# A change to a kernel

A Trainium2 kernel in raw Bass. Each change is traced through the code before it is run; then its result is given, and at the end why.

## The inputs

From the reference program:

~~~python
D_MODEL = 2048
BATCH = 1
SEQ = 256
DEPTH = 2
N_MEM = 256
HEAD_DIM = 128
MEM_HEADS = 4
MEM_WIDTH = MEM_HEADS * HEAD_DIM
LRU_WIDTH = D_MODEL - MEM_WIDTH
LRU_BLOCKS = LRU_WIDTH // HEAD_DIM
CONV_WIDTH = 4
LRU_C = 8.0
DIL_GROUPS = ((128, 1), (512, 4), (2048, 16))
DIL_WIDTH = D_MODEL - MEM_WIDTH
DIL_HEADS = DIL_WIDTH // HEAD_DIM
HEADS_PER_GROUP = DIL_HEADS // len(DIL_GROUPS)
D_FF = -(-8 * D_MODEL // (3 * 256)) * 256
Q_BLOCK = 128
N_A = DEPTH // 2
N_B = DEPTH - N_A
RMS_EPS = 1e-6
NEG_INF = -1e30
kernel_name = "yoco_rglru_dilated_swa_hybrid"
_drawn_inputs = setup_inputs
def setup_inputs(seed: int = 0) -> dict:
    key = jax.random.key(seed)
    keys = iter(jax.random.split(key, 64))
    f32 = jnp.float32
    D = D_MODEL
    def nrm(shape, scale):
        return jax.random.normal(next(keys), shape, f32) * scale
    def gain(shape):
        return 1.0 + nrm(shape, 0.05)
    a0 = jax.random.uniform(next(keys), (N_A, LRU_WIDTH), f32, 0.9, 0.999)
    sig_l = a0 ** (1.0 / LRU_C)
    lam = jnp.log(sig_l) - jnp.log1p(-sig_l)
    return {
        "x": nrm((BATCH, SEQ, D), 1.0),
        "mem": nrm((BATCH, N_MEM, D), 1.0),
        "mem_norm_g": gain((D,)),
        "a_pre_mix_g": gain((N_A, D)),
        "a_post_mix_g": gain((N_A, D)),
        "a_pre_ffn_g": gain((N_A, D)),
        "a_post_ffn_g": gain((N_A, D)),
        "a_w_in": nrm((N_A, D, 2 * LRU_WIDTH + MEM_WIDTH), D ** -0.5),
        "a_conv_w": nrm((N_A, CONV_WIDTH, LRU_WIDTH), CONV_WIDTH ** -0.5),
        "a_conv_b": nrm((N_A, LRU_WIDTH), 0.02),
        "a_gate_a_w": nrm((N_A, LRU_BLOCKS, HEAD_DIM, HEAD_DIM), HEAD_DIM ** -0.5),
        "a_gate_a_b": nrm((N_A, LRU_WIDTH), 0.1),
        "a_gate_x_w": nrm((N_A, LRU_BLOCKS, HEAD_DIM, HEAD_DIM), HEAD_DIM ** -0.5),
        "a_gate_x_b": nrm((N_A, LRU_WIDTH), 0.1),
        "a_lambda": lam,
        "a_w_mem_kv": nrm((N_A, D, 2 * MEM_WIDTH), D ** -0.5),
        "a_w_out": nrm((N_A, LRU_WIDTH + MEM_WIDTH, D), (LRU_WIDTH + MEM_WIDTH) ** -0.5),
        "a_w_ffn_in": nrm((N_A, D, 2 * D_FF), D ** -0.5),
        "a_w_ffn_out": nrm((N_A, D_FF, D), D_FF ** -0.5),
        "kv_norm_g": gain((D,)),
        "w_kv_shared": nrm((D, 2 * DIL_WIDTH), D ** -0.5),
        "b_pre_mix_g": gain((N_B, D)),
        "b_post_mix_g": gain((N_B, D)),
        "b_pre_ffn_g": gain((N_B, D)),
        "b_post_ffn_g": gain((N_B, D)),
        "b_w_in": nrm((N_B, D, DIL_WIDTH + MEM_WIDTH), D ** -0.5),
        "b_w_mem_kv": nrm((N_B, D, 2 * MEM_WIDTH), D ** -0.5),
        "b_w_out": nrm((N_B, DIL_WIDTH + MEM_WIDTH, D), (DIL_WIDTH + MEM_WIDTH) ** -0.5),
        "b_w_ffn_in": nrm((N_B, D, 2 * D_FF), D ** -0.5),
        "b_w_ffn_out": nrm((N_B, D_FF, D), D_FF ** -0.5),
    }
def setup_inputs(seed=0):
    import zlib
    import numpy as np
    out = dict(_drawn_inputs(seed))
    spreads = {}
    factors = {'mem_norm_g': 3.181, 'a_gate_a_b': 2.701, 'a_gate_x_b': 3.347, 'kv_norm_g': 7.348}
    for name, (base, spread) in spreads.items():
        noise = np.random.default_rng([zlib.crc32(name.encode()), seed]).standard_normal(out[name].shape)
        drawn = base * np.exp(spread * noise) if base else spread * noise
        out[name] = __import__('jax').numpy.asarray(drawn.astype(out[name].dtype))
    for name, factor in factors.items():
        out[name] = (out[name] * factor).astype(out[name].dtype)
    return out
~~~

## The kernel

This version passes the check below. Parts that the changes do not touch are left out, as marked.

~~~python
from contextlib import ExitStack
import concourse.bass as bass
import numpy as np
from concourse import mybir
F32 = mybir.dt.float32
F32R = mybir.dt.float32r
ALU = mybir.AluOpType
ACT = mybir.ActivationFunctionType
AX = mybir.AxisListType
P = 128
D = 2048
SEQ = 256
N_MEM = 256
TT = SEQ // P
KT = D // P
# ... lines 16 to 19 left out
D_FF = 5632
FKT = D_FF // P
COLS = 512
FT = COLS // P
UK = 2
UNIT = UK * COLS
RING = 4
CU = KT // UK
FCU = FKT // UK
EPS = 1e-6
SCALE = float(P) ** -0.5
# ... lines 31 to 35 left out
ORDER_A = [12, 13, 14, 15] + list(range(12))
# ... lines 37 to 45 left out
UNIT0, CHUNK0 = {}, {}
# ... lines 47 to 52 left out
class Sems:
    def __init__(self, sem):
# ... lines 55 to 58 left out
        self.post_g_in = sem("post_g_in")
        self.out_stored = sem("out_stored")
# ... lines 61 to 68 stand in the diff
        self.rstd_ready = sem("rstd_ready")
        self.diag_ready = sem("diag_ready")
        self.spread_done = sem("spread_done")
        self.spread_ready = sem("spread_ready")
        self.h_new = sem("h_new")
        self.hn_ready = sem("hn_ready")
        self.tp_ready = sem("tp_ready")
        self.xhi_ready = sem("xhi_ready")
        self.xT_ready = sem("xT_ready")
# ... lines 78 to 118 left out
def units_by(c):
    for name, chunks, units in STAGES:
# ... lines 121 to 128 stand in the diff
        def sb(name, shape, dt=F32):
            return ctx.enter_context(nc.sbuf_tensor(name, shape, dt))
        S = Sems(lambda name: ctx.enter_context(nc.semaphore(name)))
        landed = [ctx.enter_context(nc.semaphore(f"landed{s}")) for s in range(RING)]
# ... lines 133 to 136 left out
        piece = sb("piece", [P, 2, TT * COLS])
        kv_B = sb("kv_B", [P, 2, HEADS_M * N_MEM])
        ident = sb("identity", [P, P])
# ... lines 140 to 142 left out
        gain = sb("gain", [P, 6, KT])
# ... lines 144 to 147 left out
        x_at = (nc.sbuf_base + 31) // 32 * 32
        sb("area", [P, (x_size + m_size) // 4])
        m_at = x_at + x_size
        def at(name, shape, offset, dt=F32):
            return nc.alloc_sbuf_tensor_at(name, shape, dt, offset=offset)
# ... lines 153 to 159 stand in the diff
        d_lo = at("d_lo", [P, HEADS_D, SEQ], x_at + 12288, F32R)
        mix_hi = at("mix_hi", [P, KT, SEQ], m_at, F32R)
        mix_lo = at("mix_lo", [P, KT, SEQ], m_at + half, F32R)
# ... lines 163 to 172 left out
        v_D = at("v_D", [P, TT, HEADS_D * P], o + 12288)
        q_D = at("q_D", [P, HEADS_D, SEQ], o + 24576)
        far = at("far", [P, GROUPS, 2 * P], o + 36864)
# ... lines 176 to 182 stand in the diff
            "p (a b) -> p a b", a=2)
        kv_flat = kv_B[:].rearrange("p a b -> p (a b)")
        small = piece[:].rearrange("p a b -> p (a b)")
# ... lines 186 to 190 left out
        gemm_ps = [ctx.enter_context(nc.psum_tensor(f"gemm_ps{i}", [P, 1024], F32)) for i in range(2)]
        side_ps = [ctx.enter_context(nc.psum_tensor(f"side_ps{i}", [P, 1024], F32)) for i in range(2)]
# ... lines 193 to 200 stand in the diff
            return st[:, 2 * n:2 * n + 2]
        def rstd(n):
            return st[:, 10 + 2 * n:12 + 2 * n]
        def y_ssq(layer_stage):
            return st[:, 32:40]
        def y_rstd():
            return st[:, 40:42]
        mx, nmx, zz, rz = st[:, 44:46], st[:, 46:48], st[:, 48:50], st[:, 50:52]
        tiny, one, scrap1 = st[:, 60:61], st[:, 61:62], st[:, 62:63]
        mem_in = [ctx.enter_context(nc.semaphore(f"mem_in{q}")) for q in range(4)]
# ... lines 211 to 216 left out
        def dil_pt_ps(g):
            return (side_ps[1][:, 512:896], side_ps[0][:, 0:384], side_ps[1][:, 0:384])[g]
        def dil_o_ps(g):
# ... lines 220 to 229 stand in the diff
                    sp.dma_start(raw[:, s, :], stream[bass.ds(i * RING + s, 1)].rearrange("a p n -> (a p) n")
# ... lines 231 to 237 stand in the diff
        def _(pool):
# ... lines 239 to 244 stand in the diff
                pool.dma_start(token_buffers(name)[1][:], post_g[n:n + 1, :].to_broadcast([P, D])
                               ).then_inc(S.post_g_in, 16)
                if name == "ffn_outA":
                    pool.wait_ge(S.unit_used, UNIT0["qmB"])
# ... lines 249 to 260 stand in the diff
                            end = last and k == UK - 1 and part == 2
                            if feature:
                                mm = pe.matmul(acc[:, t * SEQ:(t + 1) * SEQ], w_part[:, slot, w], a_part,
                                               start=begin and t % 2 == 0, stop=end, skip_group_check=True)
# ... lines 265 to 313 stand in the diff
                    pe.wait_ge(S.ones_set, 1)
                k = (0, None, 1, 2, 3)[n]
                pe.wait_ge(S.diag_ready, k + 1)
                for t in range(TT):
                    mm = pe.matmul(side_ps[0][:, t * P:(t + 1) * P], ones[:], diag[:, t, :], start=True, stop=True)
                mm.then_inc(S.spread_done, 1)
            def mem_head(layer, head, step):
# ... lines 321 to 323 left out
                if step == 0:
# ... lines 325 to 330 left out
                    for t in range(TT):
                        mm = pe.matmul(ps[:, t * N_MEM:(t + 1) * N_MEM], q[:, head, t * P:(t + 1) * P],
# ... lines 333 to 383 left out
            def dil_values(i):
# ... lines 385 to 388 left out
                for g in range(GROUPS):
# ... lines 390 to 392 left out
                    for k in range(2):
                        mm = pe.matmul(dil_o_ps(g)[:, P:SEQ], v_D[:, k, v], pt[:, (1 + k) * P:(2 + k) * P],
                                       start=k == 0, stop=k == 1)
                    mm.then_inc(S.dil_o, 1)
            def pair_of(c):
                return c % 2
# ... lines 399 to 401 left out
            x_acts, m_acts, mid_acts = tiles_of(xT_hi, xT_lo), tiles_of(mix_hi, mix_lo), tiles_of(mid_hi, mid_lo)
# ... lines 403 to 406 left out
            for c in range(4):
                def after(u, c=c):
# ... lines 409 to 416 stand in the diff
            pe.wait_ge(S.xT_ready, TURN0[2])
            chunk(u0, c0, u0, pair_of(c0), True, x_acts, k_all)
            for c in range(len(XG)):
                def after(u, c=c):
                    n = CU * c + u
# ... lines 422 to 430 stand in the diff
            def wait_mix_A(u):
                if u == 0:
                    pe.wait_ge(S.m_ready, HEADS_M)
                elif u % 2 == 0:
                    pe.wait_ge(S.y_ready, u // 2)
            for c in range(4):
                u0, c0 = UNIT0["outA"] + CU * c, CHUNK0["outA"] + c
                chunk(u0, c0, u0, pair_of(c0), False, m_acts, ORDER_A, before=wait_mix_A if c == 0 else None)
            def ffn(layer, norm):
                name = "ffn_in" + layer
                u0, c0 = UNIT0[name], CHUNK0[name]
                chunk(u0, c0, u0, pair_of(c0), True, x_acts, k_all, before=turns(norm))
                spread_rstd(norm)
# ... lines 444 to 448 left out
                u0, c0 = UNIT0[name], CHUNK0[name]
# ... lines 450 to 452 left out
                        pe.wait_ge(S.mid_lo_done, first_pair + u // 2 + 1)
                with pe.Fori(0, 2) as i:
                    for c in range(2):
                        chunk(i * (2 * FCU) + (u0 + FCU * c), i * 2 + (c0 + c), u0 + FCU * c, pair_of(c0 + c), False,
                              mid_acts, list(range(FKT)), before=wait_mid if c == 0 else None)
            ffn("A", 2)
            u0, c0 = UNIT0["qmB"], CHUNK0["qmB"]
            chunk(u0, c0, u0, pair_of(c0), True, x_acts, k_all, before=turns(3))
            spread_rstd(3)
            pe.wait_ge(S.xT_ready, TURN0[4])
            for c in range(9):
                def after(u, c=c):
# ... lines 465 to 473 left out
                u0, c0 = UNIT0["kB"] + CU * c, CHUNK0["kB"] + c
# ... lines 475 to 480 left out
            def last_trios(u):
                n = 9 * CU + u
                if n in DIL_O:
                    dil_values(DIL_O.index(n))
            for c in range(4):
                u0, c0 = UNIT0["outB"] + CU * c, CHUNK0["outB"] + c
                chunk(u0, c0, u0, pair_of(c0), False, mix_B, ORDER_B, before=wait_mix_B if c == 0 else None,
                      after=last_trios if c == 0 else None)
            ffn("B", 4)
        @block.scalar
        def _(act):
            def split(n, slot, first_use=False):
                act.wait_ge(landed[slot], n_landed(n, slot))
                if not first_use:
                    act.wait_ge(S.unit_used, n + (1 - RING))
                act.activation(w_hi[:, slot, :], raw[:, slot, :], ACT.Copy).then_inc(S.hi_done, 1)
# ... lines 497 to 500 left out
            def split_range(n0, count):
                turns = count // RING if count > 2 * RING else 0
                if turns:
                    with act.Fori(0, turns) as i:
                        for u in range(RING):
                            split(i * RING + (n0 + u), (n0 + u) % RING)
                for n in range(n0 + turns * RING, n0 + count):
                    split(n, n % RING, n < RING)
            def norm_squares(n):
                src, _ = norm_plan(n)
                for t in range(TT):
                    if n + t:
                        act.wait_ge(S.sq_summed, TT * n + t)
                    if n == 0:
                        for q in range(4):
                            act.wait_ge(mem_in[q], 16)
# ... lines 517 to 523 stand in the diff
                                   ).then_inc(S.sq_summed, 1)
# ... lines 525 to 529 left out
            def x_rows(q):
# ... lines 531 to 560 stand in the diff
                act.wait_ge(S.unit_used, units_by(c + 1))
                act.activation(dst, gemm_ps[c % 2][:], ACT.Copy).then_inc(S.chunk_drained, 1)
            def drain_values(c, dst, n):
                act.wait_ge(S.unit_used, units_by(c + 1))
                for t in range(TT):
# ... lines 566 to 581 stand in the diff
                for t in range(TT):
                    ins = act.activation(piece[:, 0, t * N_MEM:(t + 1) * N_MEM],
                                         side_ps[0][:, t * N_MEM:(t + 1) * N_MEM], ACT.Exp,
                                         bias=nmx[:, t:t + 1], scale=SCALE, accum_out=zz[:, t:t + 1])
                ins.then_inc(S.att_exp, 1)
# ... lines 587 to 608 left out
            def decays(j):
# ... lines 610 to 614 left out
                for b in range(FT):
                    k = FT * j + b
                    act.activation(bb[:, b, :], rr[:, b, :], ACT.Tanh, scale=lc[:, 1, k:k + 1])
                    ins = act.activation(aa[:, b, :], rr[:, b, :], ACT.Exp, scale=lc[:, 0, k:k + 1])
# ... lines 619 to 625 left out
            def copy_xb(j, c):
# ... lines 627 to 629 left out
                act.activation(xbp[:, :, TAPS - 1:], gemm_ps[c % 2][:].rearrange("p (a b) -> p a b", a=FT), ACT.Copy
                               ).then_inc(S.chunk_drained, 1)
            def gelu(j, c):
                act.wait_ge(S.unit_used, units_by(c + 1))
                if j:
                    act.wait_ge(S.y_ready, j)
                act.activation(flat(ge[:]), gemm_ps[c % 2][:], ACT.Gelu_apprx_tanh).then_inc(S.chunk_drained, 1)
            act.dma_start(ident[:], ident_in).then_inc(S.consts_in, 16)
# ... lines 638 to 644 stand in the diff
            for n in range(CU, UNIT0["xg"]):
                split_range(n, 1)
                if n == 11:
                    copy_spread(0)
                    act.wait_ge(S.lru_abs, 1)
                    act.activation(lc[:, 2, :], lc[:, 2, :], ACT.Exp, scale=-1.0).then_inc(S.lru_ez, 1)
                if n == 12:
                    norm_squares(1)
                if n == 13:
# ... lines 654 to 661 stand in the diff
                    drain_values(3, v_B, 0)
            for n in range(7 * CU):
                split_range(UNIT0["xg"] + n, 1)
                if n == 3:
                    drain(CHUNK0["qmA"], flat(q_A[:]))
                if n % 2 == 0 and 6 <= n <= 28:
                    mem_react(0, n // 2 - 3)
                for c, (branch, j) in enumerate(XG):
                    if branch == "x" and n == LRU_AT[j]:
                        copy_xb(j, CHUNK0["xg"] + c)
# ... lines 672 to 684 stand in the diff
            def token_stage(name, units):
# ... lines 686 to 697 stand in the diff
                act.wait_ge(S.hid_ready, k)
                act.activation(flat(mid_hi[:, at_tile, :]), piece[:, 1, :], ACT.Copy).then_inc(S.mid_hi_done, 1)
            def ffn_in(layer):
                name = "ffn_in" + layer
                u0 = UNIT0[name]
# ... lines 703 to 736 left out
            for n in range(10 * CU):
# ... lines 738 to 747 left out
                if n - 4 in DIL_PT:
                    i = DIL_PT.index(n - 4)
                    for g in range(GROUPS):
                        act.wait_ge(S.dil_pt, GROUPS * i + g + 1)
                        act.activation(dPT[i][:, g * 384:(g + 1) * 384], dil_pt_ps(g), ACT.Copy).then_inc(S.dil_ptc, 1)
                if n - 4 in DIL_O:
                    i = DIL_O.index(n - 4)
                    for g in range(GROUPS):
                        act.wait_ge(S.dil_o, GROUPS * i + g + 1)
                        act.activation(d_hi[:, GROUPS * i + g, :], dil_o_ps(g), ACT.Copy).then_inc(S.d_hi, 1)
            token_stage("outB", CU)
            post_norm("outB", 6, 4, UNIT0["ffn_inB"])
# ... lines 760 to 766 stand in the diff
            steps = [0]
            def step(ins):
                steps[0] += 1
                ins.then_inc(S.dve_step, 1)
                dve.wait_ge(S.dve_step, steps[0])
            def split(n, slot):
                dve.wait_ge(S.hi_done, n + 1)
                dve.tensor_tensor(w_lo[:, slot, :], raw[:, slot, :], w_hi[:, slot, :].bitcast(F32), ALU.subtract
                                  ).then_inc(S.lo_done, 1)
            def split_range(n0, count):
                turns = count // RING if count > 2 * RING else 0
                if turns:
                    with dve.Fori(0, turns) as i:
                        for u in range(RING):
                            split(i * RING + (n0 + u), (n0 + u) % RING)
                for n in range(n0 + turns * RING, n0 + count):
                    split(n, n % RING)
            def lo_part(dst, whole, hi):
                return dve.tensor_tensor(dst, whole, hi, ALU.subtract)
            def variance(src):
                dve.tensor_scalar(st[:, 54:56], src, 1.0 / D, EPS, ALU.mult, ALU.add).then_inc(S.var_ready, 1)
            def norm_var(n):
                dve.wait_ge(S.sq_summed, TT * (n + 1))
# ... lines 790 to 793 left out
            def rstd_diag(n):
# ... lines 795 to 822 stand in the diff
                rstd_diag(n)
            def drain(c, dst):
                k = 1 if c < CHUNK0["qmA"] else 3
                dve.wait_ge(S.spread_ready, k)
                dve.wait_ge(S.unit_used, units_by(c + 1))
# ... lines 828 to 854 stand in the diff
                if stp == 0:
# ... lines 856 to 858 left out
                    dve.tensor_scalar(nmx, mx, -SCALE, None, ALU.mult).then_inc(S.att_mx, 1)
                    dve.wait_ge(S.att_exp, n + 1)
                    step(dve.reciprocal(rz, zz))
                    for t in range(TT):
                        p = piece[:, 0, t * N_MEM:(t + 1) * N_MEM]
                        ins = dve.tensor_scalar(p, p, rz[:, t:t + 1], None, ALU.mult)
# ... lines 865 to 908 left out
            def decay_constants():
# ... lines 910 to 922 left out
                step(dve.scalar_tensor_tensor(t, acc, 2.0, t, ALU.mult, ALU.add))
                step(dve.tensor_scalar(lc[:, 0, :], t, -LRU_C, None, ALU.mult))
# ... lines 925 to 931 stand in the diff
            lam = lr[:, 7, :]
            step(dve.tensor_scalar(lc[:, 7, :], lam, -1.0, None, ALU.mult))
            dve.tensor_tensor(lc[:, 2, :], lc[:, 7, :], lam, ALU.max).then_inc(S.lru_abs, 1)
            for n in range(CU, UNIT0["xg"]):
# ... lines 936 to 938 left out
                if n == 12:
# ... lines 940 to 947 stand in the diff
                    decay_constants()
            for n in range(7 * CU):
                split_range(UNIT0["xg"] + n, 1)
                if n % 2 == 0 and 6 <= n <= 28:
                    mem_react(0, n // 2 - 3)
# ... lines 953 to 963 stand in the diff
            def token_stage(name, units):
# ... lines 965 to 977 stand in the diff
                k0 = 11 * "AB".index(layer)
                def scaled(to, c, u):
                    dve.wait_ge(S.unit_used, u)
                    dve.tensor_tensor(piece[:, to, :].rearrange("p (a b) -> p a b", a=FT),
                                      gemm_ps[(c0 + to) % 2][:].rearrange("p (a b) -> p a b", a=FT),
                                      spread[:].unsqueeze(1).to_broadcast([P, FT, SEQ]), ALU.mult
                                      ).then_inc(S.chunk_drained, 1)
# ... lines 985 to 1044 left out
            for n in range(10 * CU):
# ... lines 1046 to 1050 left out
                for c in range(3):
                    if n == CU * (1 + c) + 3:
                        drain(CHUNK0["kB"] + c, kT_D[:, FT * c:FT * c + FT, :])
                    if n == CU * (4 + c) + 3:
                        drain(CHUNK0["qB"] + c, q_D[:, FT * c:FT * c + FT, :])
# ... lines 1056 to 1062 left out
                                ).then_inc(S.d_ready, 1)
            token_stage("outB", CU)
# ... lines 1065 to 1074 stand in the diff
        block = w[:, c:c + COLS].reshape(-1, P, COLS)[k_order]
        block = block.reshape(-1, UK, P, COLS).transpose(0, 2, 1, 3)
# ... lines 1077 to 1082 left out
def kernel(**inputs):
# ... lines 1084 to 1087 left out
    units = []
# ... lines 1089 to 1122 left out
~~~

## The check

Each version is built for the chip and then run in the instruction-level simulator with its race detector on. The run must end, and the outputs must be finite and agree with the reference within bounds. A version can fail by a data race, a semaphore race, a deadlock, NaN or inf, wrong values, a read of memory that it has not written, or a refusal by the build. The simulator fills memory that was never written with NaN and refuses most reads of bytes that still belong to an earlier tile. The race detector takes semaphore waits and drains, with what follows from them, as order. Queue order serves between TensorE's matmuls and transposes, except in the row-tile case below; on another engine it does not order a compute instruction's write after an earlier compute instruction's read, whatever the distance. It also counts as data races, when nothing orders them, two engines on one PSUM bank and 32-partition quadrant, reads included; two matmuls from different row tiles of one tiling mode into one bank and quadrant; and two Pool instructions in which different Q7 cores both read or both write the same 16 partitions, the cores being counted from each operand's start partition. A wait on an engine's compute instruction covers its earlier compute instructions. Most reads of SBUF or PSUM bytes last written under another tensor's name are refused, padding included.

## Change 1, to the kernel above

~~~diff
--- before.py
+++ after.py
@@ -61,8 +61,9 @@
         self.hi_done = sem("hi_done")
         self.lo_done = sem("lo_done")
         self.unit_used = sem("unit_used")
+        self.tile0_done = sem("tile0_done")
         self.chunk_drained = sem("chunk_drained")
-        self.y_scaled = sem("y_scaled")
+        self.y_squared = sem("y_squared")
         self.sq_summed = sem("sq_summed")
         self.var_ready = sem("var_ready")
         self.std_ready = sem("std_ready")
@@ -121,8 +122,9 @@
         if c <= CHUNK0[name] + chunks:
             return UNIT0[name] + units * (c - CHUNK0[name])
 NORM_GAINS = (1, 1, 1, 2, 1)
-GROUP0 = [4 * n for n in range(5)]
-TURN0 = [4 * sum(NORM_GAINS[:n]) for n in range(5)]
+GROUPS_N = KT // UK
+GROUP0 = [GROUPS_N * n for n in range(5)]
+TURN0 = [GROUPS_N * sum(NORM_GAINS[:n]) for n in range(5)]
 TOKEN_STAGES = ("outA", "ffn_outA", "outB", "ffn_outB")
 def build(nc, stream, x, mem, gains, lru, gate_w, post_g, dist, ident_in, out):
     with ExitStack() as ctx:
@@ -153,7 +155,8 @@
         half = KT * SEQ * 4
         xT_hi = at("xT_hi", [P, KT, SEQ], x_at, F32R)
         xT_lo = at("xT_lo", [P, KT, SEQ], x_at + half, F32R)
-        yg = at("yg", [P, 4, TT, COLS], x_at)
+        mem_rows = at("mem_rows", [P, 4, TT, COLS], x_at)
+        yg = at("yg", [P, GROUPS_N, TT, UK * P], x_at)
         pg = at("pg", [P, D], x_at + 16384)
         scrap = at("scrap", [P, D], x_at + 24576)
         d_hi = at("d_hi", [P, HEADS_D, SEQ], x_at, F32R)
@@ -176,7 +179,7 @@
         m_hi_B = at("m_hi_B", [P, HEADS_M, SEQ], o + 43008, F32R)
         m_lo_B = at("m_lo_B", [P, HEADS_M, SEQ], o + 47104, F32R)
         q_B = at("q_B", [P, HEADS_M, SEQ], o + 51200)
-        yg_B = at("yg_B", [P, 4, TT, COLS], m_at)
+        yg_B = at("yg_B", [P, GROUPS_N, TT, UK * P], m_at)
         pg_B = at("pg_B", [P, D], m_at + 16384)
         scrap_B = at("scrap_B", [P, D], m_at + 24576)
         kT_B, v_B = kv_B[:, 0, :].rearrange("p (a b) -> p a b", a=HEADS_M), kv_B[:, 1, :].rearrange(
@@ -193,8 +196,10 @@
         block = ctx.enter_context(nc.Block())
         def norm_plan(n):
             to_x, to_m = (xT_hi, xT_lo), (mix_hi, mix_lo)
-            return ((yg, ((0, *to_m),)), (h, ((1, *to_x),)), (h, ((2, *to_x),)),
+            return ((mem_rows, ((0, *to_m),)), (h, ((1, *to_x),)), (h, ((2, *to_x),)),
                     (h, ((4, *to_x), (3, *to_m))), (h, ((5, *to_x),)))[n]
+        def turned_ps(g):
+            return side_ps[g // 2 % 2][:, g % 2 * COLS:(g % 2 + 1) * COLS]
         def token_buffers(name):
             return (yg_B, pg_B, scrap_B) if name == "outB" else (yg, pg, scrap)
         def ssq(n):
@@ -220,10 +225,20 @@
             return (side_ps[0][:, 768:1024], side_ps[0][:, 0:256], side_ps[1][:, 0:256])[g]
         @block.sync
         def _(sp):
-            for s in range(RING):
-                cols = slice(s * COLS, (s + 1) * COLS)
-                sp.dma_start(yg[:, s, :, :], mem[:, cols].rearrange("(t p) n -> p t n", p=P)).then_inc(mem_in[s], 16)
+            def load_mem(q):
+                cols = slice(q * COLS, (q + 1) * COLS)
+                sp.dma_start(mem_rows[:, q, :, :], mem[:, cols].rearrange("(t p) n -> p t n", p=P)
+                             ).then_inc(mem_in[q], 16)
+            def load_unit(s):
                 sp.dma_start(raw[:, s, :], stream[s]).then_inc(landed[s], 16)
+            load_mem(0)
+            load_unit(0)
+            load_mem(1)
+            load_unit(1)
+            load_unit(2)
+            load_mem(2)
+            load_unit(3)
+            load_mem(3)
             with sp.Fori(1, N_UNITS // RING) as i:
                 for s in range(RING):
                     sp.wait_ge(S.lo_done, i * RING + (s + 1 - RING))
@@ -231,7 +246,7 @@
                                  ).then_inc(landed[s], 16)
             for q in range(4):
                 cols = slice(q * COLS, (q + 1) * COLS)
-                sp.wait_ge(S.h_new, 3 * 4 * TT + TT * (q + 1))
+                sp.wait_ge(S.h_new, 3 * GROUPS_N * TT + TT * (q + 1))
                 sp.dma_start(out[:, cols].rearrange("(t p) n -> p t n", p=P), h[:, :, cols]).then_inc(S.out_stored, 16)
             sp.wait_ge(S.out_stored, 16 * 4)
         @block.gpsimd
@@ -239,6 +254,7 @@
             pool.memset(ones[:], 1.0).then_inc(S.ones_set, 1)
             pool.dma_start(flat(lr[:]), lru).then_inc(S.lru_in, 16)
             pool.memset(xbp[:, :, 0:TAPS - 1], 0.0).then_inc(S.pads_zero, 1)
+            pool.wait_ge(S.unit_used, CU)
             pool.dma_start(flat(gw[:]), gate_w).then_inc(S.gates_in, 16)
             for n, name in enumerate(TOKEN_STAGES):
                 pool.wait_ge(S.unit_used, UNIT0[name])
@@ -249,12 +265,12 @@
                     pool.dma_start(flat(far[:]), dist).then_inc(S.far_in, 16)
         @block.tensor
         def _(pe):
-            def unit(n, slot, feature, acts, kts, first, last, pair):
+            def unit(n, slot, feature, acts, kts, first, last, pair, tiles):
                 acc = gemm_ps[pair]
                 pe.wait_ge(S.lo_done, n + 1)
                 for k, kt in enumerate(kts):
                     a_hi, a_lo = acts(kt)
-                    for t in range(FT if feature else TT):
+                    for t in tiles:
                         w = slice(k * COLS + (t * P if feature else 0), k * COLS + (t * P + P if feature else COLS))
                         for part, (w_part, a_part) in enumerate(((w_hi, a_hi), (w_hi, a_lo), (w_lo, a_hi))):
                             begin = first and k == 0 and part == 0
@@ -265,49 +281,57 @@
                             else:
                                 mm = pe.matmul(acc[:, t * COLS:(t + 1) * COLS], a_part[:, t * P:(t + 1) * P],
                                                w_part[:, slot, w], start=begin, stop=end)
-                mm.then_inc(S.unit_used, 1)
+                return mm
             def chunk(n, c, base, pair, feature, acts, kts, before=None, after=None):
                 if not isinstance(c, int) or c >= 2:
                     pe.wait_ge(S.chunk_drained, c - 1)
                 units = len(kts) // UK
-                for u in range(units):
+                def products(u, tiles):
+                    return unit(n + u, (base + u) % RING, feature, acts, kts[UK * u:UK * u + UK], u == 0,
+                                u == units - 1, pair, tiles)
+                for u in range(units if feature else units - 2):
                     if before:
                         before(u)
-                    unit(n + u, (base + u) % RING, feature, acts, kts[UK * u:UK * u + UK], u == 0,
-                         u == units - 1, pair)
+                    products(u, range(FT if feature else TT)).then_inc(S.unit_used, 1)
                     if after:
                         after(u)
-            def turn_group(n, q):
+                if not feature:
+                    if before:
+                        before(units - 2)
+                        before(units - 1)
+                    products(units - 2, [0])
+                    products(units - 1, [0]).then_inc(S.tile0_done, 1)
+                    products(units - 2, [1]).then_inc(S.unit_used, 1)
+                    products(units - 1, [1]).then_inc(S.unit_used, 1)
+            def turn_group(n, g):
                 src, _ = norm_plan(n)
                 if n == 0:
-                    if q == 0:
+                    if g == 0:
                         pe.wait_ge(S.consts_in, 32)
-                    pe.wait_ge(mem_in[q], 16)
+                    pe.wait_ge(mem_in[g // 2], 16)
                 elif n == 1:
-                    pe.wait_ge(S.hn_ready, q + 1)
-                    if q == 0:
+                    pe.wait_ge(S.hn_ready, g // 2 + 1)
+                    if g == 0:
                         pe.wait_ge(S.spread_ready, 1)
                 else:
-                    pe.wait_ge(S.h_new, 4 * TT * (n - 2) + TT * (q + 1))
-                if GROUP0[n] + q >= 2:
-                    m, qq = (n, q - 2) if q >= 2 else (n - 1, q + 2)
-                    pe.wait_ge(S.xT_ready, TURN0[m] + NORM_GAINS[m] * (qq + 1))
-                for k in range(4):
+                    pe.wait_ge(S.h_new, TT * (GROUPS_N * (n - 2) + g + 1))
+                if GROUP0[n] + g >= 4:
+                    m, gg = (n, g - 4) if g >= 4 else (n - 1, g + 4)
+                    pe.wait_ge(S.xT_ready, TURN0[m] + NORM_GAINS[m] * (gg + 1))
+                for k in range(UK):
                     for t in range(TT):
-                        rows = (piece[:, q % 2, t * COLS + k * P:t * COLS + (k + 1) * P] if n == 1 else
-                                src[:, q, t, k * P:(k + 1) * P] if n == 0 else
-                                src[:, t, (4 * q + k) * P:(4 * q + k + 1) * P])
-                        tr = pe.transpose(side_ps[q % 2][:, k * SEQ + t * P:k * SEQ + (t + 1) * P], rows, ident[:])
+                        col = (UK * (g % 2) + k) * P
+                        rows = (piece[:, g // 2 % 2, t * COLS + col:t * COLS + col + P] if n == 1 else
+                                src[:, g // 2, t, col:col + P] if n == 0 else
+                                src[:, t, (UK * g + k) * P:(UK * g + k + 1) * P])
+                        tr = pe.transpose(turned_ps(g)[:, k * SEQ + t * P:k * SEQ + (t + 1) * P], rows, ident[:])
                 tr.then_inc(S.tp_ready, 1)
             def turns(n):
+                ahead = 2 if n else 1
                 def before(u):
-                    if u == 0:
-                        turn_group(n, 0)
-                        turn_group(n, 1)
-                    if u in (2, 4):
-                        turn_group(n, u // 2 + 1)
-                    if u % 2 == 0:
-                        pe.wait_ge(S.xT_ready, TURN0[n] + NORM_GAINS[n] * (u // 2) + 1)
+                    for g in range(0 if u == 0 else u + ahead, min(u + ahead + 1, GROUPS_N)):
+                        turn_group(n, g)
+                    pe.wait_ge(S.xT_ready, TURN0[n] + NORM_GAINS[n] * u + 1)
                 return before
             def spread_rstd(n):
                 if n == 0:
@@ -409,8 +433,8 @@
                     n = CU * c + u
                     if n == CU - 1:
                         spread_rstd(0)
-                    if n in (14, 16, 18, 20):
-                        turn_group(1, (n - 14) // 2)
+                    if 14 <= n < 14 + GROUPS_N:
+                        turn_group(1, n - 14)
                 chunk(CU * c, c, CU * c, pair_of(c), c % 2 == 0, m_acts, k_all, before=turns(0) if c == 0 else None,
                       after=after)
             u0, c0 = UNIT0["qmA"], CHUNK0["qmA"]
@@ -422,9 +446,9 @@
                     if n % 2 == 0 and 2 <= n <= 24:
                         mem_head(0, (n // 2 - 1) // 3, (n // 2 - 1) % 3)
                     for j, at_unit in enumerate(LRU_AT):
-                        if n == at_unit + 1:
+                        if n == at_unit + 2:
                             gates(j, 0)
-                        if n == at_unit + 3:
+                        if n == at_unit + 4:
                             gates(j, 1)
                 u0, c0 = UNIT0["xg"] + CU * c, CHUNK0["xg"] + c
                 chunk(u0, c0, u0, pair_of(c0), True, x_acts, k_all, after=after)
@@ -517,7 +541,7 @@
                     elif n == 1:
                         act.wait_ge(S.x_in, 16)
                     else:
-                        act.wait_ge(S.h_new, 4 * TT * (n - 1))
+                        act.wait_ge(S.h_new, GROUPS_N * TT * (n - 1))
                     scraps, rows = ((small.rearrange("p (a b) -> p a b", a=4), src[:, :, t, :]) if n == 0 else
                                     (small, src[:, t, :]))
                     act.activation(scraps, rows, ACT.Square, accum_out=ssq(n)[:, t:t + 1]
@@ -531,30 +555,31 @@
                 if q == 0:
                     act.wait_ge(S.rstd_ready, 1)
                 if q >= 2:
-                    act.wait_ge(S.tp_ready, GROUP0[1] + q - 1)
+                    act.wait_ge(S.tp_ready, GROUP0[1] + 2 * (q - 1))
                 for t in range(TT):
                     ins = act.activation(piece[:, q % 2, t * COLS:(t + 1) * COLS], h[:, t, q * COLS:(q + 1) * COLS],
                                          ACT.Copy, scale=rstd(1)[:, t:t + 1])
                 ins.then_inc(S.hn_ready, 1)
-            def turned_hi(n, q):
+            def turned_hi(n, g):
                 _, targets = norm_plan(n)
-                act.wait_ge(S.tp_ready, GROUP0[n] + q + 1)
+                act.wait_ge(S.tp_ready, GROUP0[n] + g + 1)
                 for row, hi_to, _ in targets:
-                    for k in range(4):
-                        ins = act.activation(hi_to[:, 4 * q + k, :], side_ps[q % 2][:, k * SEQ:(k + 1) * SEQ], ACT.Copy,
-                                             scale=gain[:, row, 4 * q + k:4 * q + k + 1])
+                    for k in range(UK):
+                        kt = UK * g + k
+                        ins = act.activation(hi_to[:, kt, :], turned_ps(g)[:, k * SEQ:(k + 1) * SEQ], ACT.Copy,
+                                             scale=gain[:, row, kt:kt + 1])
                 ins.then_inc(S.xhi_ready, 1)
             def copy_spread(k):
                 act.wait_ge(S.spread_done, k + 1)
                 act.activation(spread[:], side_ps[0][:, 0:SEQ], ACT.Copy).then_inc(S.spread_ready, 1)
             def turned_chunk(n, k, u0):
-                turned_hi(n, 0)
-                turned_hi(n, 1)
-                split_range(u0 + 4, 1)
-                turned_hi(n, 2)
-                split_range(u0 + 5, 2)
-                turned_hi(n, 3)
-                split_range(u0 + 7, 1)
+                for g in range(GROUPS_N):
+                    if n == 0:
+                        split(g, g % RING, g < RING)
+                    turned_hi(n, g)
+                    if n and g in (0, 2, 3, 4, 5):
+                        u = u0 + (g + 2 if g else 3)
+                        split(u, u % RING)
                 norm_squares(n)
                 norm_std(k)
             def drain(c, dst):
@@ -566,16 +591,17 @@
                     ins = act.activation(dst[:, t, :], gemm_ps[c % 2][:, t * COLS:(t + 1) * COLS], ACT.Copy,
                                          scale=rstd(n)[:, t:t + 1])
                 ins.then_inc(S.chunk_drained, 1)
-            def y_squares(name, c):
+            def y_squares(name, c, t):
                 s = TOKEN_STAGES.index(name)
-                act.wait_ge(S.sq_summed, (s + 2) * TT)
-                act.wait_ge(S.chunk_drained, CHUNK0[name] + c)
-                for t in range(TT):
-                    act.wait_ge(S.y_scaled, TT * (4 * s + c) + t + 1)
-                    ins = act.activation(token_buffers(name)[2][:, t * COLS:(t + 1) * COLS],
-                                         gemm_ps[(CHUNK0[name] + c) % 2][:, t * COLS:(t + 1) * COLS],
-                                         ACT.Square, accum_out=y_ssq(name)[:, 2 * c + t:2 * c + t + 1])
-                ins.then_inc(S.chunk_drained, 1)
+                if t == 0:
+                    act.wait_ge(S.tile0_done, 4 * s + c + 1)
+                    if s + c:
+                        act.wait_ge(S.y_squared, TT * (4 * s + c))
+                else:
+                    act.wait_ge(S.unit_used, units_by(CHUNK0[name] + c + 1))
+                act.activation(token_buffers(name)[2][:, t * COLS:(t + 1) * COLS],
+                               gemm_ps[(CHUNK0[name] + c) % 2][:, t * COLS:(t + 1) * COLS], ACT.Square,
+                               accum_out=y_ssq(name)[:, 2 * c + t:2 * c + t + 1]).then_inc(S.y_squared, 1)
             def mem_softmax(layer, head):
                 n = HEADS_M * layer + head
                 act.wait_ge(S.att_mx, n + 1)
@@ -638,7 +664,6 @@
             act.dma_start(flat(gain[:]), gains).then_inc(S.consts_in, 16)
             act.wait_ge(S.one_set, 1)
             load_sqrt()
-            split_range(0, 4)
             act.wait_ge(S.consts_in, 32)
             turned_chunk(0, 0, 0)
             act.dma_start(h[:], x.rearrange("(t p) n -> p t n", p=P)).then_inc(S.x_in, 16)
@@ -654,8 +679,8 @@
                     norm_std(1)
                 if n in (14, 16, 18, 20):
                     x_rows((n - 14) // 2)
-                if n in (18, 20, 22, 24):
-                    turned_hi(1, (n - 18) // 2)
+                if 18 <= n < 18 + GROUPS_N:
+                    turned_hi(1, n - 18)
                 if n == 19:
                     drain_values(1, v_A, 0)
                 if n == 35:
@@ -672,13 +697,12 @@
                     if branch == "g" and n == CU * (c + 1) + 3:
                         gelu(j, CHUNK0["xg"] + c)
                 for j, at_unit in enumerate(LRU_AT):
-                    if n == at_unit + 5:
+                    if n == at_unit + 6:
                         gate_sigmoids(j, 0)
-                    if n == at_unit + 7:
+                    if n == at_unit + 8:
                         gate_sigmoids(j, 1)
-                    if n == at_unit + 8:
                         decays(j)
-                    if n == at_unit + 10:
+                    if n == at_unit + 11:
                         root(j)
                     if n == Y_AT[j]:
                         y_hi_part(j)
@@ -686,12 +710,15 @@
                 for c in range(1, 4):
                     n0 = UNIT0[name] + units * c
                     split_range(n0, 4)
-                    y_squares(name, c - 1)
+                    for t in range(TT):
+                        y_squares(name, c - 1, t)
                     split_range(n0 + 4, units - 4)
             def post_norm(name, k, norm, next_unit):
-                split_range(next_unit, 4)
                 load_sqrt()
-                y_squares(name, 3)
+                split_range(next_unit, 2)
+                y_squares(name, 3, 0)
+                split(next_unit + 2, (next_unit + 2) % RING)
+                y_squares(name, 3, 1)
                 norm_std(k)
                 turned_chunk(norm, k + 1, next_unit)
             def mid_hi_part(k, at_tile):
@@ -760,7 +787,8 @@
             ffn_in("B")
             token_stage("ffn_outB", FCU)
             load_sqrt()
-            y_squares("ffn_outB", 3)
+            for t in range(TT):
+                y_squares("ffn_outB", 3, t)
             norm_std(8)
         @block.vector
         def _(dve):
@@ -795,28 +823,31 @@
                 for t in range(TT):
                     ins = dve.tensor_scalar(diag[:, t, :], ident[:], rstd(n)[:, t:t + 1], None, ALU.mult)
                 ins.then_inc(S.diag_ready, 1)
-            def turned_lo(n, q):
+            def turned_lo(n, g):
                 _, targets = norm_plan(n)
-                dve.wait_ge(S.xhi_ready, GROUP0[n] + q + 1)
+                dve.wait_ge(S.xhi_ready, GROUP0[n] + g + 1)
                 for row, hi_to, lo_to in targets:
-                    for k in range(4):
-                        ins = dve.scalar_tensor_tensor(lo_to[:, 4 * q + k, :], side_ps[q % 2][:, k * SEQ:(k + 1) * SEQ],
-                                                       gain[:, row, 4 * q + k:4 * q + k + 1],
-                                                       hi_to[:, 4 * q + k, :].bitcast(F32), ALU.mult, ALU.subtract)
+                    for k in range(UK):
+                        kt = UK * g + k
+                        ins = dve.scalar_tensor_tensor(lo_to[:, kt, :], turned_ps(g)[:, k * SEQ:(k + 1) * SEQ],
+                                                       gain[:, row, kt:kt + 1], hi_to[:, kt, :].bitcast(F32), ALU.mult,
+                                                       ALU.subtract)
                     ins.then_inc(S.xT_ready, 1)
-            def turned_chunk(n, k, u0, h_rows=None):
-                h_rows = h_rows or (lambda q: None)
-                h_rows(0)
-                h_rows(1)
-                turned_lo(n, 0)
-                h_rows(2)
-                turned_lo(n, 1)
-                h_rows(3)
-                split_range(u0 + 4, 1)
-                turned_lo(n, 2)
-                split_range(u0 + 5, 2)
-                turned_lo(n, 3)
-                split_range(u0 + 7, 1)
+            def turned_chunk(n, k, u0, name=None):
+                for g in range(3 if n else 0):
+                    residual(name, g)
+                for g in range(GROUPS_N):
+                    if n == 0:
+                        split(g, g % RING)
+                    turned_lo(n, g)
+                    if n and g == 0:
+                        y_scale(name, 3, 1)
+                        dve.wait_ge(S.chunk_drained, CHUNK0[name] + 4)
+                    if n and g in (0, 2, 3, 4, 5):
+                        u = u0 + (g + 2 if g else 3)
+                        split(u, u % RING)
+                    if n and g + 3 < GROUPS_N:
+                        residual(name, g + 3)
                 norm_var(n)
                 dve.wait_ge(S.std_ready, k + 1)
                 step(dve.reciprocal(rstd(n), st[:, 56:58]))
@@ -828,27 +859,34 @@
                 dve.tensor_tensor(dst, gemm_ps[c % 2][:].rearrange("p (a b) -> p a b", a=FT),
                                   spread[:].unsqueeze(1).to_broadcast([P, FT, SEQ]), ALU.mult
                                   ).then_inc(S.chunk_drained, 1)
-            def y_scale(name, c):
+            def y_scale(name, c, t):
                 s = TOKEN_STAGES.index(name)
-                cc = CHUNK0[name] + c
                 y_to, g, _ = token_buffers(name)
-                dve.wait_ge(S.unit_used, units_by(cc + 1))
                 dve.wait_ge(S.post_g_in, 16 * (s + 1))
-                cols = slice(c * COLS, (c + 1) * COLS)
-                for t in range(TT):
-                    dve.tensor_tensor(y_to[:, c, t, :], gemm_ps[cc % 2][:, t * COLS:(t + 1) * COLS], g[:, cols],
-                                      ALU.mult).then_inc(S.y_scaled, 1)
+                dve.wait_ge(S.y_squared, TT * (4 * s + c) + t + 1)
+                ins = dve.tensor_tensor(
+                    y_to[:, 2 * c:2 * c + 2, t, :],
+                    gemm_ps[(CHUNK0[name] + c) % 2][:, t * COLS:(t + 1) * COLS].rearrange("p (a b) -> p a b", a=2),
+                    g[:, c * COLS:(c + 1) * COLS].rearrange("p (a b) -> p a b", a=2), ALU.mult)
+                if t == TT - 1:
+                    ins.then_inc(S.chunk_drained, 1)
             def y_norm(name, k):
-                dve.wait_ge(S.chunk_drained, CHUNK0[name] + 4)
+                s = TOKEN_STAGES.index(name)
+                dve.wait_ge(S.y_squared, TT * 4 * (s + 1))
                 step(dve.tensor_reduce(st[:, 42:44], y_ssq(name).rearrange("p (c t) -> p t c", t=TT), AX.X, ALU.add))
                 variance(st[:, 42:44])
+                dve.wait_ge(S.chunk_drained, CHUNK0[name] + 3)
                 dve.wait_ge(S.std_ready, k + 1)
                 step(dve.reciprocal(y_rstd(), st[:, 56:58]))
-            def residual(name, q):
-                cols = slice(q * COLS, (q + 1) * COLS)
+            def residual(name, g, groups=1):
+                cols = slice(g * UK * P, (g + groups) * UK * P)
                 for t in range(TT):
-                    dve.scalar_tensor_tensor(h[:, t, cols], token_buffers(name)[0][:, q, t, :], y_rstd()[:, t:t + 1],
-                                             h[:, t, cols], ALU.mult, ALU.add).then_inc(S.h_new, 1)
+                    a, b = token_buffers(name)[0][:, g:g + groups, t, :], h[:, t, cols]
+                    if groups == 1:
+                        a = a.rearrange("p a b -> p (a b)")
+                    else:
+                        b = b.rearrange("p (a b) -> p a b", a=groups)
+                    dve.scalar_tensor_tensor(b, a, y_rstd()[:, t:t + 1], b, ALU.mult, ALU.add).then_inc(S.h_new, 1)
             def mem_react(layer, slot):
                 head, stp = slot // 3, slot % 3
                 n = HEADS_M * layer + head
@@ -925,7 +963,6 @@
                 dve.tensor_scalar(lc[:, 1, :], t, LRU_C, None, ALU.mult).then_inc(S.lru_c, 1)
             dve.memset(one, 1.0)
             dve.memset(tiny, 1e-30).then_inc(S.one_set, 1)
-            split_range(0, 4)
             dve.wait_ge(S.consts_in, 32)
             turned_chunk(0, 0, 0)
             dve.wait_ge(S.lru_in, 16)
@@ -940,8 +977,8 @@
                     norm_var(1)
                 if n == 13:
                     norm_rstd(1, 1)
-                if n in (18, 20, 22, 24):
-                    turned_lo(1, (n - 18) // 2)
+                if 18 <= n < 18 + GROUPS_N:
+                    turned_lo(1, n - 18)
                 if n == 27:
                     drain(2, kT_B)
                 if n == 30:
@@ -953,11 +990,11 @@
                 for j, at_unit in enumerate(LRU_AT):
                     if at_unit <= n < at_unit + TAPS:
                         conv(j, TAPS - 1 - (n - at_unit))
-                    if n == at_unit + 8:
+                    if n == at_unit + 9:
                         lru_input(j)
-                    if n == at_unit + 9:
+                    if n == at_unit + 10:
                         lru_ratio(j)
-                    if n == at_unit + 11:
+                    if n == at_unit + 12:
                         lru_scan(j)
                     if n == Y_AT[j]:
                         lru_out(j)
@@ -965,13 +1002,15 @@
                 for c in range(1, 4):
                     n0 = UNIT0[name] + units * c
                     split_range(n0, 4)
-                    y_scale(name, c - 1)
+                    for t in range(TT):
+                        y_scale(name, c - 1, t)
                     split_range(n0 + 4, units - 4)
             def post_norm(name, k, norm, next_unit):
-                split_range(next_unit, 4)
-                y_scale(name, 3)
+                split_range(next_unit, 2)
+                y_scale(name, 3, 0)
+                split(next_unit + 2, (next_unit + 2) % RING)
                 y_norm(name, k)
-                turned_chunk(norm, k + 1, next_unit, lambda q: residual(name, q))
+                turned_chunk(norm, k + 1, next_unit, name)
             def ffn_in(layer):
                 name = "ffn_in" + layer
                 u0, c0 = UNIT0[name], CHUNK0[name]
@@ -1065,10 +1104,14 @@
             post_norm("outB", 6, 4, UNIT0["ffn_inB"])
             ffn_in("B")
             token_stage("ffn_outB", FCU)
-            y_scale("ffn_outB", 3)
+            y_scale("ffn_outB", 3, 0)
             y_norm("ffn_outB", 8)
             for q in range(4):
-                residual("ffn_outB", q)
+                if q == 1:
+                    y_scale("ffn_outB", 3, 1)
+                if q == 3:
+                    dve.wait_ge(S.chunk_drained, CHUNK0["ffn_outB"] + 4)
+                residual("ffn_outB", 2 * q, 2)
 def tiles(w, k_order, cols):
     out = []
     for c in cols:
~~~

### Trace

1. The hunks, in order.
   - Sems: adds `tile0_done`; `y_scaled` becomes `y_squared`.
   - Constants: `GROUPS_N` = 16/2 = 8, `GROUP0` = 0, 8, 16, 24, 32, `TURN0` = 0, 8, 16, 24, 40.
   - Buffers: `mem_rows` is a new name over `x_at`; `yg` and `yg_B` become [P, 8, 2, 256], same bytes.
   - `turned_ps(g)`: one 512-column bank of `side_ps` per group, four slots.
   - sync: interleaved first loads; `h_new` thresholds.
   - gpsimd: the gate DMA waits `unit_used` 8.
   - tensor: `unit` takes `tiles`; `chunk` reorders the last two units of non-feature chunks; `turn_group` and `turns` work on groups of two; `after` of the first four chunks issues `turn_group(1, n - 14)` for n 14..21; gates move one unit later.
   - scalar: `turned_hi`, `turned_chunk`, `y_squares` per tile, call sites moved.
   - vector: `turned_lo`, `turned_chunk`, `residual` per group; `y_scale` per tile; `y_norm` with changed waits.

2. Slots of `turned_ps`. Groups 0, 1, 2, 3 take `side_ps[0]` bank 0 and bank 1, then `side_ps[1]` bank 0 and bank 1; group 4 returns to the first. Reuse waits `TURN0[m] + NORM_GAINS[m] * (gg + 1)`: for norm 2, group 4, that is 16 + 1 = 17, which is the `turned_lo` of group 0. Across norms, norm 1 group 0 waits m = 0, gg = 4, so 5. The PSUM page asks for a guard by bank and quadrant, and these waits give one per bank.

3. `turns`. With norm 0, `ahead` is 1: u = 0 issues groups 0 and 1, u = 1 issues 2, u = 6 issues 7, u = 7 issues none. With other norms `ahead` is 2: u = 0 issues 0, 1, 2, u = 5 issues 7. All eight are issued, since these chunks are feature chunks whose loop runs the full `units`. For norm 3 the wait 24 + 2u + 1 is the first target (x) of group u, and the m target is covered by the wait for 40.

4. Startup on ACT and DVE. `split(g)` and `turned_hi(0, g)` alternate. Split 4 waits `unit_used` 1; unit 0 needs `lo_done` 1 and `xT_ready` 1, which come from `split(0)` and `turned_lo(0, 0)`. The PE's group 2 before unit 1 waits only on `mem_in[1]`. No cycle in the start.

5. Non-feature chunks. `for u in range(units if feature else units - 2)` runs u = 0..5 for CU = 8 and calls `before`, `products`, `after`. The block after it calls `before(units - 2)` and `before(units - 1)` and the four products. It contains no call of `after`. So `after(6)` and `after(7)` vanish in every non-feature chunk of `CU` units. Which callers pass `after` there?

6. outB, c = 0: `last_trios` loses n = 78 and 79. ACT tests `n - 4 in DIL_O` with n up to 79, so a served entry is at most 75. The definition of `DIL_O` is left out, but any entry ACT consumes is issued at u of at most 3. That caller loses nothing the consumer needs.

7. The first four chunks: `chunk(CU * c, c, CU * c, pair_of(c), c % 2 == 0, m_acts, k_all, ..., after=after)`. Chunk 1 has `feature` False, so `after` runs for n = 8..13 only, and units 14 and 15 get no `after`. Chunk 2 is a feature chunk with n = 16..23. The condition `14 <= n < 14 + GROUPS_N` therefore issues `turn_group(1, 2)` to `turn_group(1, 7)`; groups 0 and 1 are never issued. Chunk 3 loses n = 30 and 31, which have no work in the printed conditions.

8. Effect on `tp_ready`. Norm 0 leaves it at 8. The six groups of norm 1 can bring it to 14. The consumer is unchanged in count: `act.wait_ge(S.tp_ready, GROUP0[n] + g + 1)` for g = 0..7 waits for 9..16, at ACT's n = 18..25.

9. Does something stall sooner, or race?
   - PE after unit 16: group 2 waits `hn_ready` 2 (ACT `x_rows(1)` at n = 16) and `xT_ready` 7; `tp_ready` becomes 9. Group 3 makes it 10.
   - ACT n = 18: `x_rows(2)` waits 8 + 2 = 10, met; `turned_hi(1, 0)` waits 9, met, and reads `side_ps[0]` bank 0, which holds old values of norm 0 and of the `spread_rstd(0)` product. These are written, and ordered by the same wait.
   - PE group 4 waits `hn_ready` 3 and `xT_ready` 9, given by `turned_lo(1, 0)`; `tp_ready` 11. Group 5 waits `xT_ready` 10; `tp_ready` 12.
   - ACT n = 20: `x_rows(3)` waits 12, met. PE group 6 waits `hn_ready` 4 and `xT_ready` 11, group 7 waits 12: `tp_ready` 13, then 14.
   - ACT n = 22 and 23: `turned_hi(1, 4)` and `turned_hi(1, 5)` wait 13 and 14, met.
   - ACT n = 24: `turned_hi(1, 6)` waits 15.
   The bank reuse stays behind the `xT_ready` waits, so the stale reads cause no conflict on the way.

10. Who can give the fifteenth `tp_ready`? The next `turn_group` on the PE is for norm 2, in `ffn("A", 2)`. Before it stand units 25 to 31 and `pe.wait_ge(S.xT_ready, TURN0[2])`, which is 16. Unit 25 needs `lo_done` 26, hence ACT's split 25, which stands in ACT's queue behind the blocked `turned_hi(1, 6)`. DVE likewise cannot pass `turned_lo(1, 6)`, which waits `xhi_ready` 15. PE, ACT and DVE wait on each other for ever. Even if the splits had continued, the wait for 16 before the qmA chunk could not be met with only six groups.

11. `tile0_done`. It is incremented in every non-feature chunk, so value chunks 1 and 3 add two before outA. `y_squares("outA", 3, 0)` waits for 4, while 2 + 3 chunks already give 5. On ACT the last guard before it is `split(next_unit + 1)`, needing `unit_used` of `next_unit - 2`, which does not cover the tile-0 products of the last two units. A read of the bank against the PE's writes would be unordered there. This lies in outA, beyond the stop of step 10.

12. Residual path. `y_norm` waits `chunk_drained` of `CHUNK0 + 3` before reading chunks 0 to 2 of `yg`; group 6 of `residual` comes at g = 3, after the `CHUNK0 + 4` wait at g = 0. In ffn_outB the wait stands at q = 3, just ahead of chunk 3's rows. These reads are ordered.

13. Weighing. The lost `after` calls are certain on every schedule and bite near unit 25, long before outA, where the surplus `tile0_done` count could make a data race. No earlier race, unwritten read or illegal operand turned up. The forecast is a deadlock, with ACT waiting for a `tp_ready` value that the PE never produces.

Verdict before the run: it deadlocks (chance of passing: 3 in 100).

### Result

The version deadlocked.

~~~text
DeadlockException: Deadlock detected!
simulate(): machine quiescent with 49 timeline(s) still parked — deadlock:
  core 0 I-10728: parked on SemWait { wait: SyncWait { sync_type: semaphore, id: 122, ant_name: Some("xhi_ready"), wait_mode: sem_ge_imm, wait_value: Some(15), wait_reg: None }, receive_overhead_ns: 7 }
  core 0 I-12509: parked on SemWait { wait: SyncWait { sync_type: semaphore, id: 107, ant_name: Some("lo_done"), wait_mode: sem_ge_reg, wait_value: None, wait_reg: Some("SP_tmp_110") }, receive_overhead_ns: 0 }
  core 0 I-157: parked on SemWait { wait: SyncWait { sync_type: semaphore, id: 108, ant_name: Some("unit_used"), wait_mode: sem_ge_imm, wait_value: Some(88), wait_reg: None }, receive_overhead_ns: 8 }
  core 0 I-783: parked on SemWait { wait: SyncWait { sync_type: semaphore, id: 107, ant_name: Some("lo_done"), wait_mode: sem_ge_imm, wait_value: Some(26), wait_reg: None }, receive_overhead_ns: 29 }
[cut]
~~~

## Trying a fix

Steps 7 to 10 found it: the parked `xhi_ready` 15 and `lo_done` 26 follow from the missing `after(6)` and `after(7)` of chunk 1. Step 11 adds `tile0_done`, raised by value chunks too. The repair below restores both calls and counts only `TOKEN_STAGES` chunks.

~~~diff
--- before.py
+++ after.py
@@ -287,8 +287,9 @@
                     pe.wait_ge(S.chunk_drained, c - 1)
                 units = len(kts) // UK
+                early = any(UNIT0[s] <= base < UNIT0[s] + 4 * units for s in TOKEN_STAGES)
                 def products(u, tiles):
                     return unit(n + u, (base + u) % RING, feature, acts, kts[UK * u:UK * u + UK], u == 0,
                                 u == units - 1, pair, tiles)
-                for u in range(units if feature else units - 2):
+                for u in range(units - 2 if early else units):
                     if before:
                         before(u)
@@ -296,5 +297,5 @@
                     if after:
                         after(u)
-                if not feature:
+                if early:
                     if before:
                         before(units - 2)
@@ -304,4 +305,7 @@
                     products(units - 2, [1]).then_inc(S.unit_used, 1)
                     products(units - 1, [1]).then_inc(S.unit_used, 1)
+                    if after:
+                        after(units - 2)
+                        after(units - 1)
             def turn_group(n, g):
                 src, _ = norm_plan(n)
~~~

Value chunks run every unit with its `after`, so all eight norm 1 groups are issued and `tp_ready` reaches 16. `tile0_done` rises four times per token stage, matching `4 * s + c + 1`; `base` stays a Python integer inside `Fori`. outB keeps its tile order and regains its two calls. The remaining risk is a later race in the token stages, on rows or `pg`, that the deadlock hid; the printed waits appear to cover those. Chance of passing: 80 in 100.

The patched version passed the check.

The pass confirms the restored calls and the `tile0_done` count together; no run tested either repair alone, and the patched version was not run on a chip. The patch cures the fault and adds no wait. It gives up the early tile in the value chunks, where `drain_values` waits for `unit_used` and could not use it. The two calls restored in outB were not shown to be needed: by step 6, ACT serves no entry above 75.

## Why change 1 failed

The deciding rule is in the code: a wait above the sum of the increments that can run without passing that wait is never met. The groups of norm 2 would raise `tp_ready` past 14, but on the PE they stand behind units that wait on the blocked engines. The Trainium skill's page on debugging hangs lists unsatisfiable semaphore waits as a cause of hangs, so a chip would hang too (not run).

Before the change one loop ran every unit of every chunk and called its hook after each, whatever `feature` was, so the hooks at n = 14 and later could not be lost.

The trace in hindsight. Steps 5, 7 and 8 decided it, and the message bears out the two waits of step 10.

Step 5 asked which callers lose `after`. Steps 6 and 7 took two; the calls in `for c in range(9)` are left out, so that stage stayed unexamined. Step 6 rests on a bound, as `DIL_O` is left out.

The second fault, in step 11, was not reached, so its race was never shown by a run. The patched version does not have it: only token-stage chunks increment `tile0_done`, so the wait for 4 means the fourth outA chunk.

To carry over. When a change peels the last trips off a shared loop, check for every caller that each hook in the loop body still runs in the peeled part, and, for each wait on a semaphore that those hooks raise, count the increments that can come before it.
